# A change to a kernel

A Trainium2 kernel in Tile for eight cores. Each change is traced through the code before it is run; then its result is given, and at the end why.

## The inputs

From the reference program:

~~~python
D_MODEL = 1024
BATCH = 1
SEQ = 1024
DEPTH = 2
GRID_W = 64
CTX_LEN = 256
HEAD_DIM = 64
D_CONV = 512
CONV_K = 31
NA_HEADS = 8
NA_MAX_ROWS = 8
NA_COLS = 16
WA_HEADS = 8
WA_KV_HEADS = 2
WA_WINDOW = 128
WA_BLOCK = 128
ROPE_BASE = 10000.0
EPS = 1e-6
D_NA = NA_HEADS * HEAD_DIM
D_WA = WA_HEADS * HEAD_DIM
D_WA_KV = WA_KV_HEADS * HEAD_DIM
SPLIT_SIZES = (2 * D_CONV, D_CONV, D_NA, D_NA, D_NA, D_NA, D_WA, D_WA_KV, D_WA_KV, D_WA, 3 * D_MODEL)
D_IN = sum(SPLIT_SIZES)
SPLIT_POINTS = tuple(int(v) for v in np.cumsum(SPLIT_SIZES)[:-1])
SPLIT_STARTS = (0,) + SPLIT_POINTS
kernel_name = 'hybrid_conv_natten_swa_prefix_dit_block'
_drawn_inputs = setup_float32
def setup_float32(seed: int = 0) -> dict:
    key = jax.random.key(0)
    ks = jax.random.split(key, 24)
    L = DEPTH
    def nrm(k, shape, s):
        return jax.random.normal(k, shape, jnp.float32) * s
    return {
        'x': nrm(ks[0], (BATCH, SEQ, D_MODEL), 1.0),
        'c': nrm(ks[1], (BATCH, D_MODEL), 1.0),
        'ctx': nrm(ks[2], (BATCH, CTX_LEN, D_MODEL), 1.0),
        'c_ctx': nrm(ks[3], (D_MODEL,), 1.0),
        'norm_g': 1.0 + nrm(ks[4], (L, D_MODEL), 0.02),
        'w_ada': nrm(ks[5], (L, D_MODEL, 3 * D_MODEL), 0.5 * D_MODEL ** -0.5),
        'b_ada': nrm(ks[6], (L, 3 * D_MODEL), 0.02),
        'w_in': nrm(ks[7], (L, D_MODEL, D_IN), D_MODEL ** -0.5),
        'conv_w': nrm(ks[8], (L, CONV_K, D_CONV), CONV_K ** -0.5),
        'conv_b': nrm(ks[9], (L, D_CONV), 0.02),
        'cln_g': 1.0 + nrm(ks[10], (L, D_CONV), 0.02),
        'cln_b': nrm(ks[11], (L, D_CONV), 0.02),
        'w_proj_a': nrm(ks[12], (L, D_CONV, D_MODEL), D_CONV ** -0.5),
        'na_q_norm': 1.0 + nrm(ks[13], (L, HEAD_DIM), 0.02),
        'na_k_norm': 1.0 + nrm(ks[14], (L, HEAD_DIM), 0.02),
        'na_rpb': nrm(ks[15], (L, NA_HEADS, 2 * NA_MAX_ROWS - 1, 2 * NA_COLS - 1), 0.1),
        'w_proj_b': nrm(ks[16], (L, D_NA, D_MODEL), D_NA ** -0.5),
        'wa_q_norm': 1.0 + nrm(ks[17], (L, HEAD_DIM), 0.02),
        'wa_k_norm': 1.0 + nrm(ks[18], (L, HEAD_DIM), 0.02),
        'wa_sink': nrm(ks[19], (L, WA_HEADS), 1.0),
        'w_proj_c': nrm(ks[20], (L, D_WA, D_MODEL), D_WA ** -0.5),
        'w_o': nrm(ks[21], (L, D_MODEL, D_MODEL), D_MODEL ** -0.5),
    }
def setup_float32(seed=0):
    import zlib
    import numpy as np
    out = dict(_drawn_inputs(seed))
    spreads = {}
    factors = {'ctx': 4.247,
     'norm_g': 8.0,
     'b_ada': 5.991,
     'conv_b': 8.0,
     'cln_g': 8.0,
     'cln_b': 8.0,
     'na_q_norm': 8.0,
     'na_k_norm': 8.0,
     'na_rpb': 8.0,
     'wa_q_norm': 8.0,
     'wa_k_norm': 8.0,
     'wa_sink': 8.0}
    for name, (base, spread) in spreads.items():
        noise = np.random.default_rng([zlib.crc32(name.encode()), seed]).standard_normal(out[name].shape)
        drawn = base * np.exp(spread * noise) if base else spread * noise
        out[name] = jnp.asarray(drawn.astype(out[name].dtype))
    for name, factor in factors.items():
        out[name] = (out[name] * factor).astype(out[name].dtype)
    return out
def setup_inputs():
    return {k: jnp.asarray(v).astype(jnp.bfloat16) for k, v in setup_float32(0).items()}
~~~

## The kernel

This version passes the check below. Parts that the changes do not touch are left out, as marked.

~~~python
import contextlib
import numpy as np
import ml_dtypes
import concourse.bass as bass
from concourse import mybir
BF = mybir.dt.bfloat16
F16 = mybir.dt.float16
F32 = mybir.dt.float32
AF = mybir.ActivationFunctionType
OP = mybir.AluOpType
AX = mybir.AxisListType
ALL8 = ("core_a", "core_b", "hbm")
# ... lines 13 to 22 left out
def _tables():
    bf = ml_dtypes.bfloat16
    P = np.arange(128)
    ident = np.eye(128)
# ... lines 27 to 32 left out
    sel = np.zeros((128, 128))
# ... lines 34 to 43 left out
    cs = np.zeros((8, 128, 256), np.float32)
# ... lines 45 to 47 left out
    for c in range(8):
# ... lines 49 to 55 left out
        b0 = min(max(c - 2, 0), 3)
# ... lines 57 to 62 left out
        w0 = min(max(c - 1, 0), 5)
        kp = 128 * w0 + np.arange(384)
        wam[c][np.abs(kp[None, :] - t[:, None]) <= 128] = 0.0
    masks = np.concatenate([nam[:, :, ::-1], wam, np.zeros((8, 128, 256))], axis=2).astype(bf)
    return consts, cs, masks
def kernel(tc, ins, outs):
    nc = tc.nc
    consts_np, cs_np, masks_np = _tables()
    consts_d = nc.inline_tensor(consts_np, name="kconsts")
    cs_d = nc.inline_tensor(cs_np, name="kcossin")
    masks_d = nc.inline_tensor(masks_np, name="kmasks")
    fpad = [nc.dram_tensor(f"fpad{l}", (8, 832), BF) for l in range(2)]
    pid = nc.partition_id()
    b0 = (pid > 2) + (pid > 3) + (pid > 4)
    w0 = (pid > 1) + (pid > 2) + (pid > 3) + (pid > 4) + (pid > 5)
    nback = (pid > 0) + (pid > 1) + (pid > 5) + (pid > 6)
    RG = [list(range(8))]
    w_in = ins["w_in"]
    with contextlib.ExitStack() as es:
        pool = lambda name, bufs: es.enter_context(tc.sbuf_pool(name=name, bufs=bufs))
        one = pool("one", 1)
        wring = pool("wring", 4)
        xtp = pool("xtp", 2)
        sm = pool("sm", 2)
        pp = pool("pp", 2)
        dgp = pool("dgp", 3)
        mmp = es.enter_context(tc.psum_pool(name="mmp", bufs=3))
        spp = es.enter_context(tc.psum_pool(name="spp", bufs=2))
        ptp = es.enter_context(tc.psum_pool(name="ptp", bufs=1))
        es.enter_context(tc.manual_schedule(engines={mybir.EngineType.PE, mybir.EngineType.Pool}))
        def mmps():
            return mmp.tile([128, 512], F32, name="mm", tag="mm")
        def bigps():
            return spp.tile([128, 1024], F32, name="S", tag="S")
        def ptps(dt=F16):
            return ptp.tile([128, 1024], dt, name="ptps", tag="ptps")
        def wchunk(src):
            w = wring.tile([128, 8, 512], BF, name="w", tag="w")
            kk, n = src.shape[0] // 128, src.shape[1]
            v = w[:].rearrange("p a b -> p (a b)")[:, 0:kk * n].rearrange("p (k n) -> p k n", n=n)
            nc.sync.dma_start(out=v, in_=src.rearrange("(k p) n -> p k n", p=128))
            return v
        def broadcast(cc, i, dst, src):
            cc.remote_dma_broadcast_einops(dst, src, remote_sem=cc.sems[i], repeat="R p f -> S p R f")
            cc.wait_inc(cc.sems[i], 16, acquire=[dst])
        def rsqrt(out, src):
            n, f = src.shape[0], src.shape[1]
            v = sm.tile([128, 160], F32, name="nv")[0:n, 0:f]
            a = sm.tile([128, 160], F32, name="na")[0:n, 0:f]
            b = sm.tile([128, 160], F32, name="nb")[0:n, 0:f]
            I32 = mybir.dt.int32
            nc.vector.tensor_scalar(v, src, EPS, None, op0=OP.add)
            nc.vector.tensor_scalar(a.bitcast(I32), v.bitcast(I32), 1, None, op0=OP.logical_shift_right)
            nc.vector.tensor_scalar(b.bitcast(I32), a.bitcast(I32), -1.0, float(0x5F3759DF), op0=OP.mult, op1=OP.add)
            for it in range(2):
# ... lines 118 to 175 stand in the diff
        nc.vector.scalar_tensor_tensor(cc2[:], th[:], 1.0, cols[:, 0:16], op0=OP.add, op1=OP.mult)
        csl = one.tile([128, 8, 4], F16, name="csl")
        ccv = cc2[:].rearrange("p (s k) -> p s k", s=2)
        cslv = csl[:].rearrange("p k s -> p s k")
        nc.vector.tensor_scalar(cc2[:], cc2[:], 0.5, None, op0=OP.mult)
        nc.vector.tensor_copy(cslv[:, 0:2], ccv)
        nc.vector.tensor_tensor(cslv[:, 2:4], ccv, cslv[:, 0:2], op=OP.subtract)
        msend = one.tile([128, 2, 6], F32, name="msend")
        mall = one.tile([128, 2, 8, 6], F32, name="mall")
        mod = one.tile([128, 2, 2, 24], F32, name="mod")
        amul = one.tile([128, 2, 2, 8], F32, name="amul")
        hgate = one.tile([128, 2, 2, 8], F32, name="hgate")
        def ada(l, wada):
            mps = mmps()
            for t in range(3):
                for k in range(8):
# ... lines 192 to 217 stand in the diff
        nc.scalar.copy(xT[:, :, 128:160], ps[:, 0:256].rearrange("p (k t) -> p k t", t=32))
        def norm_stat(sq, st, k):
            nc.tensor.matmul(st[:, 0:160], o1024, sq[:, k, :], start=(k == 0), stop=(k == 7))
        sq = one.tile([128, 8, 160], BF, name="sq", tag="sq")
        nc.scalar.activation(sq[:], xT[:], AF.Square)
# ... lines 223 to 248 stand in the diff
            nc.gpsimd.tensor_tensor(bias[t % 2][:, :, 256:896], bias[t % 2][:, :, 256:896], masks[:, 0:640].unsqueeze(1).to_broadcast([128, 2, 640]), op=OP.add)
        TAPS = (16, 15)
        def build_dg(l, t, c):
            d = dgp.tile([128, 16, 128], BF, name="dg", tag="dg")
            n, a = TAPS[c], 31 * l + 16 * c
            nc.gpsimd.tensor_tensor(d[:, 0:n, :], ident.unsqueeze(1).to_broadcast([128, n, 128]),
                                    cw[:, t, a:a + n].unsqueeze(2).to_broadcast([128, n, 128]), op=OP.mult)
# ... lines 256 to 263 stand in the diff
            if not full:
                everyK = one.tile([128, 8, 800], F16, name="everyK1", tag="everyK")
                everyV = one.tile([128, 8, 800], F16, name="everyV1", tag="everyV")
                es2.close()
                cc = es2.enter_context(tc.collective(replica_groups=RG, sems=3, shared_outs=[
                    everyK[:].rearrange("p r f -> p (r f)"), everyV[:].rearrange("p r f -> p (r f)"), everyE[:, 1:9].rearrange("p r n t -> p r (n t)")]))
            rr = sm.tile([128, 160], F32, name="rr")
            rsqrt(rr[:], nst[:, 0:160])
            xn = one.tile([128, 8, 160], F32, name="xn", tag="raw")
            h = one.tile([128, 8, 160], F16, name="h")
            hd_ = xn if full else h
            if full:
                hlo = one.tile([128, 8, 160], F16, name="hlo", tag="hlo")
            for k0 in (0, 4):
                nc.vector.tensor_tensor(xn[:, k0:k0 + 4], xT[:, k0:k0 + 4], rr[:].unsqueeze(1).to_broadcast([128, 4, 160]), op=OP.mult)
                for k in range(k0, k0 + 4):
                    nc.vector.tensor_scalar(hd_[:, k, 0:128], xn[:, k, 0:128], amul[:, l, 0, k:k + 1], mod[:, l, 0, k:k + 1], op0=OP.mult, op1=OP.add)
                    nc.scalar.activation(hd_[:, k, 128:160], xn[:, k, 128:160], AF.Identity, bias=mod[:, l, 1, k:k + 1], scale=amul[:, l, 1, k:k + 1])
                    if full:
                        nc.scalar.copy(h[:, k, :], xn[:, k, :])
                        nc.vector.tensor_tensor(hlo[:, k, :], xn[:, k, :], h[:, k, :], op=OP.subtract)
# ... lines 285 to 294 left out
            def groups(n, nt):
                g = 2 if nt == 160 else 4
                return [list(range(a, min(a + g, n))) for a in range(0, n, g)]
# ... lines 298 to 300 left out
                return (one.tile([128, 8, 160], F32, name="raw", tag="raw"), one.tile([128, 8, 160], F16, name="sqa", tag="sq"))
            def norm_collect(tl, ps, t0, n, nt, gcol):
                raw, sqa = tl
# ... lines 304 to 314 left out
                hl = sm.tile([64, 160], BF, name="hl")
# ... lines 316 to 319 left out
            def norm_scale(tl, hl, nt, g):
                rb = mmps()
                for i, t in enumerate(g):
                    nc.tensor.matmul(rb[:, i * nt:(i + 1) * nt], bcm[0:64, t, :], hl[:, 0:nt], start=True, stop=True)
                rv = tl[0][:, g[0]:g[-1] + 1, 0:nt]
                nc.vector.tensor_tensor(rv, rv, v3(rb[:, 0:len(g) * nt], nt), op=OP.mult)
# ... lines 326 to 338 left out
            def to_parts(hi, lo, src):
                if full:
                    split(hi, lo, src)
                else:
                    nc.scalar.copy(hi, src)
            def wsl(nm, n=512, o=0):
                return wchunk(w_in[l, :, ST[nm] + o:ST[nm] + o + n])
            NK = 10 if full else 5
            sndK = one.tile([128, 10, 160], F16, name="sndK", tag="snd")
            sndV = one.tile([128, 5, 160], F16, name="sndV", tag="sndV")
            tk = norm_tiles()
            w = wsl("nk")
            for g in groups(4, 160):
                norm_collect(tk, gemm(w, [t * 128 for t in g], 160, True), g[0], len(g), 160, cols[:, 64 + l:65 + l])
            wkv = wsl("wkv", 256)
            norm_collect(tk, gemm(wkv, [0], 160, True), 4, 1, 160, cols[:, 68 + l:69 + l])
            w = wsl("nv")
            gs = groups(4, 160)
            nc.scalar.copy(sndV[:, 0:2, :].rearrange("p n t -> p (n t)"), gemm(w, [0, 128], 160))
            hlk = norm_rs(tk, 160, 5)
            nc.scalar.copy(sndV[:, 2:4, :].rearrange("p n t -> p (n t)"), gemm(w, [256, 384], 160))
            nc.scalar.copy(sndV[:, 4, :], gemm(wkv, [128], 160))
            broadcast(cc, 2 if full else 1, everyV[:], sndV[:].rearrange("p n t -> p (n t)"))
            wb_ = wsl("glu", 512, 512)
            wa_ = wsl("glu")
            ao = one.tile([128, 4, 160], F16, name="ao", tag="ao")
            def glu(g):
                psb = gemm(wb_, [t * 128 for t in g], NT)
                tb = sm.tile([128, 512], F32, name="tb")
                n = len(g) * NT
                nc.scalar.activation(tb[:, 0:n], psb, AF.Tanh, scale=0.5)
                psa = gemm(wa_, [t * 128 for t in g], NT)
# ... lines 371 to 376 stand in the diff
            to_parts(sndK[:, 0:4, :], sndK[:, 5:9, :], raw[:, 0:4, :])
            to_parts(sndK[:, 4, :], sndK[:, 9, :], raw[:, 4, :])
# ... lines 379 to 385 stand in the diff
            if full:
                nc.gpsimd.tensor_copy(sE[:, :, 30:62], ao[:, :, 128:160])
# ... lines 388 to 393 stand in the diff
                nc.gpsimd.tensor_copy(ax[:, :, 173:205], ao[:, :, 128:160])
# ... lines 395 to 405 stand in the diff
                    gw[bi] = wsl(("agate", "ngate", "wgate")[bi])
                ps = gemm(gw[bi], [t * 128 for t in g], NT)
                n = len(g) * NT
                tb = sm.tile([128, 512], F32, name="tb")
                nc.scalar.activation(tb[:, 0:n], ps, AF.Tanh, scale=0.5)
                nc.vector.scalar_tensor_tensor(gates[:, 4 * bi + g[0]:4 * bi + g[-1] + 1, 0:NT], v3(tb[:, 0:n], NT), 1.0, v3(ps, NT), op0=OP.add, op1=OP.mult)
            tq = norm_tiles()
            w = wsl("nq")
            for g in ggs:
                norm_collect(tq, gemm(w, [t * 128 for t in g], NT, True), g[0], len(g), NT, qg[:, 0:1])
# ... lines 416 to 435 stand in the diff
            load_bias(l, 0)
# ... lines 437 to 463 stand in the diff
            nc.vector.tensor_copy(kw[:, :, 0:4], evK[:, bass.ds(b0, 5), 0:4, 0:128])
            if full:
                nc.vector.tensor_copy(kw[:, :, 4:8], evK[:, bass.ds(b0, 5), 5:9, 0:128])
            nc.vector.tensor_copy(kww[:, :, 0], evK[:, bass.ds(w0, 3), 4, 0:128])
            if full:
                nc.vector.tensor_copy(kww[:, :, 1], evK[:, bass.ds(w0, 3), 9, 0:128])
            TW = [(0, 0), (4, 0), (0, 4)] if full else [(0, 0)]
            lf = everyE[:, bass.ds(pid, 1)].rearrange("p o n t -> p (o n) t")
            rt = everyE[:, bass.ds(pid + 2, 1)].rearrange("p o n t -> p (o n) t")
            nc.vector.tensor_copy(ax[:, :, 0:15], lf[:, :, 15:30])
            nc.vector.tensor_copy(ax[:, :, 143:158], rt[:, :, 0:15])
            if full:
                nc.vector.tensor_copy(ax[:, :, 158:173], lf[:, :, 47:62])
                nc.vector.tensor_copy(ax[:, :, 205:220], rt[:, :, 30:45])
            br = [one.tile([128, 4, 160], F16, name=f"br{i}") for i in range(3)]
            ac = one.tile([128, 4, 160], F16, name="ac", tag="ao")
            st_ = {}
            def conv(t):
                ps = mmps()
                NW = 190 if full else 128
                for a in range(31):
                    c = a // 16
                    if a % 16 == 0 and (l, t, c) not in dgs:
                        dgs[l, t, c] = build_dg(l, t, c)
                    nc.tensor.matmul(ps[:, 0:NW], dgs[l, t, c][:, a % 16, :], ax[:, t, a:a + NW], start=(a == 0), stop=(a == 30))
                cb = cols[:, 38 + 4 * l + t:39 + 4 * l + t]
                nc.scalar.activation(ac[:, t, 0:128], ps[:, 0:128], AF.Identity, bias=cb)
                if full:
                    nc.scalar.activation(ac[:, t, 128:160], ps[:, 158:190], AF.Identity, bias=cb)
            def predg(i):
                t, c = i // 2, i % 2
                if (l, t, c) not in dgs:
                    dgs[l, t, c] = build_dg(l, t, c)
            def ln_mean():
# ... lines 498 to 505 left out
            def ln_var():
# ... lines 507 to 522 left out
            def merge(j, g):
                if j not in mw:
                    mw[j] = wsl("merge", 512, 512 * j)
                ps = gemm(mw[j], [t * 128 for t in g], NT)
                nc.scalar.activation(mg[:, 4 * j + g[0]:4 * j + g[-1] + 1, 0:NT], v3(ps, NT), AF.Tanh, scale=0.5)
            mgv = mg[:].rearrange("p (b m) t -> p b m t", b=3)
            wp = {}
            def projw(b):
                if b not in wp:
                    wp[b] = wchunk(ins[("w_proj_a", "w_proj_b", "w_proj_c")[b]][l])
                return wp[b]
            def proj(m, bs):
                n = len(bs)
                ps = mmps()
                for i, bi in enumerate(bs):
                    for k in range(4):
                        nc.tensor.matmul(ps[:, i * NT:(i + 1) * NT], projw(bi)[:, k, m * 128:(m + 1) * 128], br[bi][:, k, 0:NT], start=(k == 0), stop=(k == 3))
                yt = sm.tile([128, 2, 160], F32, name="yt")
                nc.vector.scalar_tensor_tensor(yt[:, 0:n, 0:NT], mgv[:, bs[0]:bs[-1] + 1, m, 0:NT], 1.0, v3(ps[:, 0:n * NT], NT), op0=OP.add, op1=OP.mult)
                if n == 2:
                    if m == 0:
                        st_["yab"] = one.tile([128, 8, 160], F32, name="yab", tag="raw")
# ... lines 545 to 565 stand in the diff
                A = {}
                lo, n = (0, 896) if kind == 0 else (128, 640)
                nb = n // 128
                Q = qn if kind == 0 else qw
                def begin():
                    A["sums"] = sm.tile([128, 8], F32, name="sums")
                    A["nm"] = sm.tile([128, 8], F32, name="nmx")
                def scores(t):
# ... lines 574 to 576 left out
                    for part in range(3 if kind == 0 else 2):
                        for ti, (oq, ok) in enumerate(TW):
                            for e in range(2):
                                pb = slice(64 * e, 64 * e + 64)
                                q = Q[pb, oq + t, 0:128]
                                if kind == 0:
# ... lines 583 to 587 left out
                    for e in range(2):
                        hd = 2 * t + e if kind == 0 else t + 4 * e
                        sf = pp.tile([128, 896], F32, name="sf", tag="sf")
                        nm = A["nm"][:, hd:hd + 1]
# ... lines 592 to 600 left out
                def ptrans(t, e):
                    pt = ptps()
# ... lines 603 to 617 left out
                def finish():
# ... lines 619 to 621 left out
                        nc.vector.tensor_tensor(es_[:], A["nm"][:], skx[:, 0, l * 8:l * 8 + 8], op=OP.add)
# ... lines 623 to 630 left out
                def finish2():
                    pt = ptps()
# ... lines 633 to 635 left out
                def cscores(gq):
                    S = bigps()
                    for hh in range(4):
                        hd = 4 * gq + hh
                        t, e = (hd // 2, hd % 2) if kind == 0 else (hd % 4, hd // 4)
                        pb = slice(64 * e, 64 * e + 64)
                        for ti, (oq, ok) in enumerate(TW):
                            kt = (t if kind == 0 else 4) + (5 if ok else 0)
                            nc.tensor.matmul(S[32 * hh:32 * hh + 32, 0:256], Q[pb, oq + t, 128:160], evK[pb, :, kt, 128:160], start=(ti == 0), stop=(ti == 2))
                    nm = sm.tile([128, 1], F32, name="nm")
                    nc.vector.reduce_max(nm[:], S[:, 0:256], axis=AX.X, negate=True)
                    if kind == 1:
                        nc.vector.tensor_tensor(nm[:], nm[:], skx[:, 1, 16 + gq:17 + gq], op=OP.min)
                    P = pp.tile([128, 896], F16, name="P", tag="P")
                    sc = sm.tile([128, 1], F32, name="sc")
                    nc.scalar.activation(P[:, 0:256], S[:, 0:256], AF.Exp, bias=nm[:], accum_out=sc[:])
                    if kind == 1:
                        ec = sm.tile([128, 1], F32, name="ec")
                        nc.scalar.activation(ec[:], skx[:, 0, 16 + gq:17 + gq], AF.Exp, bias=nm[:])
                        nc.vector.tensor_tensor(sc[:], sc[:], ec[:], op=OP.add)
                    rc = sm.tile([128, 1], F32, name="rc")
                    nc.vector.reciprocal(rc[:], sc[:])
                    P2 = pp.tile([128, 256], F16, name="P2", tag="P2")
                    nc.vector.tensor_scalar(P2[:], P[:, 0:256], rc[:], 0.5, op0=OP.mult, op1=OP.mult)
                    A["P2", gq] = P2
                def cpv(gq):
                    if gq == 0:
                        A["Oc"] = mmps()
                    pt = ptps()
                    for b in range(2):
                        nc.tensor.transpose(pt[:, b * 128:(b + 1) * 128], A["P2", gq][:, b * 128:(b + 1) * 128], id16[:, :])
                    PT = pp.tile([128, 896], F16, name="PT", tag="PT")
                    nc.vector.tensor_copy(PT[:, 0:256], pt[:, 0:256])
                    for hh in range(4):
                        hd = 4 * gq + hh
                        for b in range(2):
                            rhs = vn[:, 5 + b, hd * 64:hd * 64 + 64] if kind == 0 else vw[:, 3 + b, gq * 64:gq * 64 + 64]
                            nc.tensor.matmul(A["Oc"][0:32, hd * 64:hd * 64 + 64], PT[:, b * 128 + 32 * hh:b * 128 + 32 * hh + 32], rhs, start=(b == 0), stop=(b == 1))
                def cfinish():
                    Onc = sm.tile([32, 512], F16, name="Onc")
                    nc.vector.tensor_copy(Onc[:], A["Oc"][0:32, :])
                    A["Onc"] = Onc
                def cfinish2():
                    pt = ptps()
                    for t in range(4):
                        nc.tensor.transpose(pt[:, t * 32:(t + 1) * 32], A["Onc"][:, t * 128:(t + 1) * 128], id16[0:32, 0:32])
# ... lines 682 to 704 stand in the diff
                fn()
                acc += wt
                while done < len(fill) and done < len(fill) * acc / tot:
                    fill[done]()
                    done += 1
            while done < len(fill):
                fill[done]()
                done += 1
            y = one.tile([128, 8, 160], F16, name="y", tag="qn")
            for m in range(8):
                proj(m, (2,))
            if full:
                xT2 = xtp.tile([128, 8, 160], F32, name="xT1", tag="xT")
                sq = one.tile([128, 8, 160], BF, name="sq", tag="sq")
# ... lines 719 to 728 stand in the diff
                for mi in range(0, 4, 2):
                    ps = mmps()
                    for i in range(2):
                        for k in range(8):
                            nc.tensor.matmul(ps[:, i * NT:(i + 1) * NT], w[:, k, (mi + i) * 128:(mi + i + 1) * 128], y[:, k, 0:NT], start=(k == 0), stop=(k == 7))
                    m0 = 4 * j + mi
                    for i in range(2):
                        m = m0 + i
                        dst = xT2 if full else xb
                        nc.vector.scalar_tensor_tensor(dst[:, m, 0:128], ps[:, i * NT:i * NT + 128], hgate[:, l, 0, m:m + 1], xT[:, m, 0:128], op0=OP.mult, op1=OP.add)
                        if full:
                            nc.vector.scalar_tensor_tensor(xT2[:, m, 128:160], ps[:, i * NT + 128:i * NT + 160], hgate[:, l, 1, m:m + 1], xT[:, m, 128:160], op0=OP.mult, op1=OP.add)
                    if full:
                        nc.scalar.activation(sq[:, m0:m0 + 2], xT2[:, m0:m0 + 2], AF.Square)
                        if prev is not None:
                            for i in range(2):
                                norm_stat(sq, nst, prev + i)
                        prev = m0
                    else:
# ... lines 748 to 758 stand in the diff
            es2.close()
~~~

## The check

Each version is built for the chip and then run in the instruction-level simulator with its race detector on. The run must end, and the outputs must be finite and agree with the reference within bounds. A version can fail by a data race, a semaphore race, a deadlock, NaN or inf, wrong values, a read of memory that it has not written, or a refusal by the build. The simulator fills memory that was never written with NaN and refuses most reads of bytes that still belong to an earlier tile. Tile gives a tile its slot at its first write; tiles of one tag take their slots in the order in which the code first writes them, while other ready work may be reordered; a deadlock over slots is found when the kernel is built.

## Change 1, to the kernel above

~~~diff
--- before.py
+++ after.py
@@ -118,58 +118,47 @@
                 nc.vector.tensor_tensor(a, b, b, op=OP.mult)
                 nc.vector.scalar_tensor_tensor(a, v, -0.5, a, op0=OP.mult, op1=OP.mult)
                 nc.vector.scalar_tensor_tensor(out if it else b, a, 1.5, b, op0=OP.add, op1=OP.mult)
+        warm = one.tile([128, 1], F32, name="warm")
+        nc.vector.memset(warm[:], 0.0)
+        nc.scalar.activation(warm[:], warm[:], AF.Tanh)
         cst = one.tile([128, 15 * 128], BF, name="cst")
-        R1a = one.tile([38, 128], BF, name="R1a")
+        Rc = one.tile([16, 128], BF, name="Rc")
+        R1a = one.tile([22, 128], BF, name="R1a")
         R1b = one.tile([32, 128], BF, name="R1b")
-        nc.sync.dma_start(out=R1a[0:8, :], in_=ins["c"][0, :].rearrange("(k p) -> k p", p=128))
-        nc.sync.dma_start(out=R1a[8:16, :], in_=ins["c_ctx"][:].rearrange("(k p) -> k p", p=128))
+        xt_in = one.tile([128, 1024], BF, name="xt_in", tag="vn")
+        cx_in = one.tile([32, 1024], BF, name="cx_in", tag="qn")
+        nc.sync.dma_start(out=Rc[0:8, :], in_=ins["c"][0, :].rearrange("(k p) -> k p", p=128))
         nc.scalar.dma_start(out=cst[:, 0:256], in_=consts_d[:, 0:256])
-        nc.scalar.dma_start(out=R1a[16:32, :], in_=ins["norm_g"][:, :].rearrange("l (k p) -> (l k) p", p=128))
-        nc.scalar.dma_start(out=R1a[32:38, :], in_=ins["b_ada"][:, :].rearrange("l (k p) -> (l k) p", p=128))
+        nc.gpsimd.dma_start(out=Rc[8:16, :], in_=ins["c_ctx"][:].rearrange("(k p) -> k p", p=128))
         def adachunk(l):
             w = wring.tile([128, 8, 512], BF, name="w", tag="w")
             nc.sync.dma_start(out=w[:, :, 0:384], in_=ins["w_ada"][l].rearrange("(k p) n -> p k n", p=128))
             return w
         wada = adachunk(0)
-        xt_in = one.tile([128, 1024], BF, name="xt_in", tag="vn")
-        cx_in = one.tile([32, 1024], BF, name="cx_in", tag="qn")
         nc.scalar.dma_start(out=xt_in[:], in_=ins["x"][0])
-        nc.scalar.dma_start(out=cx_in[:], in_=ins["ctx"][0])
-        nc.scalar.dma_start(out=cst[:, 256:1920], in_=consts_d[:, 256:1920])
+        nc.gpsimd.dma_start(out=cx_in[:], in_=ins["ctx"][0])
+        nc.scalar.dma_start(out=R1a[0:6, :], in_=ins["b_ada"][:, :].rearrange("l (k p) -> (l k) p", p=128))
+        nc.scalar.dma_start(out=R1a[6:22, :], in_=ins["norm_g"][:, :].rearrange("l (k p) -> (l k) p", p=128))
+        nc.gpsimd.dma_start(out=cst[:, 256:1920], in_=consts_d[:, 256:1920])
         ident, o1024, o512, perm, sel, ones = [cst[:, i * 128:(i + 1) * 128] for i in range(6)]
         statm = cst[:, 768:896].rearrange("p (t h) -> p t h", h=16)
         bcm = cst[:, 896:1920].rearrange("p (t c) -> p t c", c=128)
-        R2 = one.tile([62, 512], BF, name="R2", tag="sndV")
-        nc.gpsimd.dma_start(out=R2[:], in_=ins["conv_w"][:, :, :].rearrange("l t c -> (l t) c"))
-        cs = one.tile([128, 256], F32, name="cs")
-        nc.gpsimd.dma_start(out=cs[:], in_=cs_d[bass.ds(pid, 1), :, :].rearrange("o p f -> (o p) f"))
+        everyE = one.tile([128, 10, 4, 62], F16, name="everyE")
+        nc.vector.memset(everyE[:], 0.0)
         fpts = []
         for l in range(2):
             fpt = one.tile([8, 22, 64], BF, name=f"fpt{l}", tag=("kw", "mg")[l])
-            nc.gpsimd.memset(fpt[:], 0.0)
-            nc.gpsimd.dma_start(out=fpt[:, 4:19, 1:32], in_=ins["na_rpb"][l])
+            nc.vector.memset(fpt[:], 0.0)
             fpts.append(fpt)
-        everyE = one.tile([128, 10, 4, 62], F16, name="everyE")
-        nc.gpsimd.memset(everyE[:], 0.0)
-        masks = one.tile([128, 1280], BF, name="masks")
-        nc.gpsimd.dma_start(out=masks[:], in_=masks_d[bass.ds(pid, 1), :, :].rearrange("o p f -> (o p) f"))
-        sk1 = one.tile([1, 16], BF, name="sk1")
-        nc.gpsimd.dma_start(out=sk1[:], in_=ins["wa_sink"][:, :].rearrange("l h -> (l h)").unsqueeze(0))
-        sk4 = one.tile([4, 2], BF, name="sk4")
-        nc.gpsimd.dma_start(out=sk4[:], in_=ins["wa_sink"][0].rearrange("(g h) -> h g", h=4))
-        for r, nm in ((0, "conv_b"), (8, "cln_g"), (16, "cln_b")):
-            nc.scalar.dma_start(out=R1b[r:r + 8, :], in_=ins[nm][:, :].rearrange("l (k p) -> (l k) p", p=128))
-        for r, nm in ((24, "na_q_norm"), (26, "na_k_norm"), (28, "wa_q_norm"), (30, "wa_k_norm")):
-            for h in range(2):
-                nc.scalar.dma_start(out=R1b[r:r + 2, h * 64:(h + 1) * 64], in_=ins[nm][:, :])
-        cosb = cs[:, 0:128].unsqueeze(1)
-        sinb = cs[:, 128:256].unsqueeze(1)
+        bias = [one.tile([128, 2, 896], BF, name=f"bias{i}") for i in range(2)]
+        for i in range(2):
+            nc.vector.memset(bias[i][:, :, 0:256], 0.0)
         id16 = one.tile([128, 128], F16, name="id16")
         nc.vector.tensor_copy(id16[:], ident)
         cols = one.tile([128, 70], F32, name="cols")
         ps = ptps(BF)
-        nc.tensor.transpose(ps[:, 0:38], R1a[:, :], ident[0:38, 0:38])
-        nc.vector.tensor_copy(cols[:, 0:38], ps[:, 0:38])
+        nc.tensor.transpose(ps[:, 0:16], Rc[:, :], ident[0:16, 0:16])
+        nc.vector.tensor_copy(cols[:, 0:16], ps[:, 0:16])
         th = sm.tile([128, 16], F32, name="th")
         nc.scalar.activation(th[:], cols[:, 0:16], AF.Tanh, scale=0.5)
         cc2 = sm.tile([128, 16], F32, name="cc2")
@@ -192,26 +181,30 @@
                     nc.tensor.matmul(mps[:, t * 4:t * 4 + 4], wada[:, k, t * 128:(t + 1) * 128], csl[:, k, :], start=(k == 0), stop=(k == 7))
             msv = msend[:, l].rearrange("p (a s) -> p a s", s=2)
             mpv = mps[:, 0:12].rearrange("p (a s) -> p a s", s=4)
-            nc.vector.tensor_tensor(msv, mpv[:, :, 0:2], cols[:, 32 + 3 * l:35 + 3 * l].unsqueeze(2).to_broadcast([128, 3, 2]), op=OP.add)
+            nc.vector.tensor_tensor(msv, mpv[:, :, 0:2], cols[:, 16 + 3 * l:19 + 3 * l].unsqueeze(2).to_broadcast([128, 3, 2]), op=OP.add)
             nc.vector.tensor_tensor(msv, msv, mpv[:, :, 2:4], op=OP.add)
         def mods(l):
             mv = mall[:, l].rearrange("p r (t s) -> p s r t", t=3)
             for s in range(2):
                 nc.vector.tensor_copy(mod[:, l, s, :].rearrange("p (r t) -> p r t", t=3), mv[:, s])
-                nc.vector.scalar_tensor_tensor(amul[:, l, s], mod[:, l, s, 8:16], 1.0, cols[:, 16 + 8 * l:24 + 8 * l], op0=OP.add, op1=OP.mult)
+                nc.vector.scalar_tensor_tensor(amul[:, l, s], mod[:, l, s, 8:16], 1.0, cols[:, 22 + 8 * l:30 + 8 * l], op0=OP.add, op1=OP.mult)
                 nc.vector.tensor_scalar(hgate[:, l, s], mod[:, l, s, 16:24], 0.5, None, op0=OP.mult)
         everyK = one.tile([128, 8, 1600], F16, name="everyK", tag="everyK")
         everyV = one.tile([128, 8, 800], F16, name="everyV", tag="everyV")
         es2 = contextlib.ExitStack()
         cc = es2.enter_context(tc.collective(replica_groups=RG, sems=5, shared_outs=[
             mall[:, 0], everyK[:].rearrange("p r f -> p (r f)"), everyV[:].rearrange("p r f -> p (r f)"), everyE[:, 1:9].rearrange("p r n t -> p r (n t)"), mall[:, 1]]))
-        ada(0, wada)
-        broadcast(cc, 0, mall[:, 0], msend[:, 0])
         xT = xtp.tile([128, 8, 160], F32, name="xT0", tag="xT")
         ps = ptps(BF)
         for k in range(8):
             nc.tensor.transpose(ps[:, k * 128:(k + 1) * 128], xt_in[:, k * 128:(k + 1) * 128], ident)
         nc.vector.tensor_copy(xT[:, :, 0:128], ps[:].rearrange("p (k t) -> p k t", t=128))
+        pm = mmps()
+        ps = pm[:].bitcast(BF)
+        nc.tensor.transpose(ps[:, 0:22], R1a[:, :], ident[0:22, 0:22])
+        nc.vector.tensor_copy(cols[:, 16:38], ps[:, 0:22])
+        ada(0, wada)
+        broadcast(cc, 0, mall[:, 0], msend[:, 0])
         ps = ptps(BF)
         for k in range(8):
             nc.tensor.transpose(ps[:, k * 32:(k + 1) * 32], cx_in[:, k * 128:(k + 1) * 128], ident[0:32, 0:32])
@@ -223,26 +216,45 @@
         nst = mmps()
         for k in range(8):
             norm_stat(sq, nst, k)
+        for r, nm in ((24, "na_q_norm"), (26, "na_k_norm"), (28, "wa_q_norm"), (30, "wa_k_norm")):
+            nc.gpsimd.dma_start(out=R1b[r:r + 2, :].rearrange("p (h d) -> p h d", h=2), in_=ins[nm][:, :].unsqueeze(1).to_broadcast([2, 2, 64]))
+        for r, nm in ((0, "conv_b"), (8, "cln_g"), (16, "cln_b")):
+            nc.gpsimd.dma_start(out=R1b[r:r + 8, :], in_=ins[nm][:, :].rearrange("l (k p) -> (l k) p", p=128))
+        cs = one.tile([128, 256], F32, name="cs")
+        nc.gpsimd.dma_start(out=cs[:], in_=cs_d[bass.ds(pid, 1), :, :].rearrange("o p f -> (o p) f"))
+        cosb = cs[:, 0:128].unsqueeze(1)
+        sinb = cs[:, 128:256].unsqueeze(1)
+        sk1 = one.tile([1, 16], BF, name="sk1")
+        sk4 = one.tile([4, 2], BF, name="sk4")
+        R2 = one.tile([62, 512], BF, name="R2", tag="sndV")
+        nc.gpsimd.dma_start(out=R2[:], in_=ins["conv_w"][:, :, :].rearrange("l t c -> (l t) c"))
+        for l in range(2):
+            nc.gpsimd.dma_start(out=fpts[l][:, 4:19, 1:32], in_=ins["na_rpb"][l])
+        nc.gpsimd.dma_start(out=sk1[:], in_=ins["wa_sink"][:, :].rearrange("l h -> (l h)").unsqueeze(0))
+        nc.gpsimd.dma_start(out=sk4[:], in_=ins["wa_sink"][0].rearrange("(g h) -> h g", h=4))
+        masks = one.tile([128, 1280], BF, name="masks")
+        nc.gpsimd.dma_start(out=masks[:], in_=masks_d[bass.ds(pid, 1), :, :].rearrange("o p f -> (o p) f"))
         ps = ptps(BF)
-        for t in range(4):
-            nc.tensor.transpose(ps[:, t * 62:(t + 1) * 62], R2[:, t * 128:(t + 1) * 128], ident[0:62, 0:62])
-        nc.tensor.transpose(ps[:, 248:280], R1b[:, :], ident[0:32, 0:32])
+        nc.tensor.transpose(ps[:, 0:32], R1b[:, :], ident[0:32, 0:32])
+        nc.vector.tensor_copy(cols[:, 38:70], ps[:, 0:32])
         cw = one.tile([128, 4, 62], BF, name="cw")
-        nc.vector.tensor_scalar(cw[:].rearrange("p t a -> p (t a)"), ps[:, 0:248], 0.5, None, op0=OP.mult)
-        nc.vector.tensor_copy(cols[:, 38:70], ps[:, 248:280])
-        mps = mmps()
-        nc.tensor.matmul(mps[:, 0:16], ones[0:1, :], sk1[:], start=True, stop=True)
-        nc.tensor.matmul(mps[:, 16:18], sel[0:4, :], sk4[:], start=True, stop=True)
         skx = one.tile([128, 2, 18], F32, name="skx")
-        nc.vector.tensor_copy(skx[:, 0], mps[:, 0:18])
-        nc.vector.tensor_scalar(skx[:, 1], mps[:, 0:18], -1.0, None, op0=OP.mult)
-        for l in range(2):
-            fpr = one.tile([8, 22, 64], BF, name=f"fpr{l}", tag=("snd", "hlo")[l])
-            nc.vector.tensor_copy(fpr[:], fpts[l][:, ::-1, ::-1])
-            nc.gpsimd.dma_start(out=fpad[l][:, :].rearrange("h (a b) -> h a b", b=64), in_=fpr[:, bass.ds(nback * 2, 13), :])
-        bias = [one.tile([128, 2, 896], BF, name=f"bias{i}") for i in range(2)]
-        for i in range(2):
-            nc.gpsimd.memset(bias[i][:, :, 0:256], 0.0)
+        def taps():
+            ps = ptps(BF)
+            for t in range(4):
+                nc.tensor.transpose(ps[:, t * 62:(t + 1) * 62], R2[:, t * 128:(t + 1) * 128], ident[0:62, 0:62])
+            nc.vector.tensor_scalar(cw[:].rearrange("p t a -> p (t a)"), ps[:, 0:248], 0.5, None, op0=OP.mult)
+            mps = mmps()
+            nc.tensor.matmul(mps[:, 0:16], ones[0:1, :], sk1[:], start=True, stop=True)
+            nc.tensor.matmul(mps[:, 16:18], sel[0:4, :], sk4[:], start=True, stop=True)
+            nc.vector.tensor_copy(skx[:, 0], mps[:, 0:18])
+            nc.vector.tensor_scalar(skx[:, 1], mps[:, 0:18], -1.0, None, op0=OP.mult)
+            for l in range(2):
+                fpr = one.tile([8, 22, 64], BF, name=f"fpr{l}", tag=("qw", "gates")[l])
+                nc.vector.tensor_copy(fpr[:], fpts[l][:, ::-1, ::-1])
+                nc.gpsimd.dma_start(out=fpad[l][:, :].rearrange("h (a b) -> h a b", b=64), in_=fpr[:, bass.ds(nback * 2, 13), :])
+            for i in range(3):
+                dgs[0, i // 2, i % 2] = build_dg(0, i // 2, i % 2)
         def load_bias(l, t):
             src = bass.AP(tensor=fpad[l], offset=48 + 1664 * t, ap=[[1, 128], [832, 2], [1, 640]])
             nc.sync.dma_start(out=bias[t % 2][:, :, 256:896], in_=src)
@@ -256,8 +268,6 @@
             return d
         mods(0)
         dgs = {}
-        for i in range(2):
-            dgs[0, 0, i] = build_dg(0, 0, i)
         for l in range(2):
             full = l == 0
             NT = 160 if full else 128
@@ -371,6 +381,8 @@
                 nc.vector.scalar_tensor_tensor(ao[:, g[0]:g[-1] + 1, 0:NT], v3(tb[:, 0:n], NT), 1.0, v3(psa, NT), op0=OP.add, op1=OP.mult)
             ggs = groups(4, NT)
             glu(ggs[0])
+            if full:
+                taps()
             for g in groups(5, 160):
                 norm_scale(tk, hlk, 160, g)
             raw = tk[0]
@@ -379,7 +391,6 @@
             for g in ggs[1:]:
                 glu(g)
             rope(raw[:, 4:5, 0:128], sndK[:, 4:5, 0:128], sndK[:, 9:10, 0:128], 1)
-            broadcast(cc, 1 if full else 0, everyK[:], sndK[:, 0:NK].rearrange("p n t -> p (n t)"))
             sE = one.tile([128, 4, 62], F16, name="sE")
             nc.gpsimd.tensor_copy(sE[:, :, 0:15], ao[:, :, 0:15])
             nc.gpsimd.tensor_copy(sE[:, :, 15:30], ao[:, :, 113:128])
@@ -388,6 +399,7 @@
             else:
                 nc.gpsimd.memset(sE[:, :, 30:62], 0.0)
             broadcast(cc, 3 if full else 2, everyE[:, 1:9].rearrange("p r n t -> p r (n t)"), sE[:].rearrange("p n t -> p (n t)"))
+            broadcast(cc, 1 if full else 0, everyK[:], sndK[:, 0:NK].rearrange("p n t -> p (n t)"))
             ax = one.tile([128, 4, 220], F16, name="ax")
             nc.gpsimd.tensor_copy(ax[:, :, 15:143], ao[:, :, 0:128])
             if full:
@@ -395,11 +407,11 @@
             evK = everyK[:].rearrange("p r (n t) -> p r n t", t=160)
             evV = everyV[:].rearrange("p r (n t) -> p r n t", t=160)
             qn = one.tile([128, 8, 160], F16, name="qn", tag="qn")
-            qw = one.tile([128, 8, 160], F16, name="qw")
+            qw = one.tile([128, 8, 160], F16, name="qw", tag="qw")
             qg = one.tile([128, 2], F32, name="qg")
             nc.vector.tensor_scalar(qg[:, 0:1], cols[:, 62 + l:63 + l], 0.125, None, op0=OP.mult)
             nc.vector.tensor_scalar(qg[:, 1:2], cols[:, 66 + l:67 + l], 0.125, None, op0=OP.mult)
-            gates = one.tile([128, 12, 160], F16, name="gates")
+            gates = one.tile([128, 12, 160], F16, name="gates", tag="gates")
             gw = {}
             def gate(bi, g):
                 if bi not in gw:
@@ -416,20 +428,7 @@
             w = wsl("wq")
             for g in ggs:
                 norm_collect(tq, gemm(w, [(64 * t, 256 + 64 * t) for t in g], NT, True), 4 + g[0], len(g), NT, qg[:, 1:2])
-            for g in ggs[:1]:
-                gate(0, g)
             hlq = norm_rs(tq, NT, 8)
-            for g in ggs[1:]:
-                gate(0, g)
-            for g in ggs[:1]:
-                gate(1, g)
-            raw = tq[0]
-            for g in groups(8, NT):
-                norm_scale(tq, hlq, NT, g)
-            to_parts(qw[:, 0:4, 0:NT], qw[:, 4:8, 0:NT], raw[:, 4:8, 0:NT])
-            to_parts(qn[:, 0:4, 0:NT], qn[:, 4:8, 0:NT], raw[:, 0:4, 0:NT])
-            for g in ggs[1:]:
-                gate(1, g)
             vc = one.tile([128, 5, 256], F16, name="vc", tag="hlo")
             for i in range(5):
                 nc.gpsimd.tensor_copy(vc[:, i, :].rearrange("p (r t) -> p r t", t=32), evV[:, :, i, 128:160])
@@ -437,27 +436,32 @@
             load_bias(l, 1)
             vn = one.tile([128, 7, 512], F16, name="vn", tag="vn")
             vw = one.tile([128, 5, 128], F16, name="vw")
-            def vtrans(b):
-                ps = ptps()
-                if b == 7:
-                    for i in range(5):
-                        src = evV[:, bass.ds(w0 + i, 1), 4, 0:128].rearrange("p o t -> p (o t)") if i < 3 else vc[:, 4, (i - 3) * 128:(i - 2) * 128]
-                        nc.tensor.transpose(ps[:, i * 128:(i + 1) * 128], src, id16[:, :])
-                    nc.vector.tensor_copy(vw[:].rearrange("p b c -> p (b c)"), ps[:, 0:640])
-                    return
-                nb = min(2, 7 - b)
-                for bb in range(nb):
-                    for t in range(4):
-                        i = b + bb
-                        src = evV[:, bass.ds(b0 + i, 1), t, 0:128].rearrange("p o t -> p (o t)") if i < 5 else vc[:, t, (i - 5) * 128:(i - 4) * 128]
-                        nc.tensor.transpose(ps[:, (bb * 4 + t) * 128:(bb * 4 + t + 1) * 128], src, id16[:, :])
-                dst = vn[:, b:b + nb, :].rearrange("p b c -> p (b c)")
-                if b % 4:
-                    nc.scalar.copy(dst, ps[:, 0:nb * 512])
+            blocks = []
+            for i in range(7):
+                for t in range(4):
+                    blocks.append(evV[:, bass.ds(b0 + i, 1), t, 0:128].rearrange("p o t -> p (o t)") if i < 5 else vc[:, t, (i - 5) * 128:(i - 4) * 128])
+            vnf = vn[:].rearrange("p b c -> p (b c)")
+            for q0 in range(0, 28, 8):
+                if q0 % 16 == 0:
+                    pv16 = spp.tile([128, 2048], F16, name="S16", tag="S")
+                o = (q0 % 16) * 128
+                n = min(8, 28 - q0)
+                for i in range(n):
+                    nc.tensor.transpose(pv16[:, o + i * 128:o + (i + 1) * 128], blocks[q0 + i], id16[:, :])
+                if q0 % 16:
+                    nc.scalar.copy(vnf[:, q0 * 128:(q0 + n) * 128], pv16[:, o:o + n * 128])
                 else:
-                    nc.vector.tensor_copy(dst, ps[:, 0:nb * 512])
-            for b in (0, 2, 4, 6, 7):
-                vtrans(b)
+                    nc.vector.tensor_copy(vnf[:, q0 * 128:(q0 + n) * 128], pv16[:, o:o + n * 128])
+            ps = ptps()
+            for i in range(5):
+                src = evV[:, bass.ds(w0 + i, 1), 4, 0:128].rearrange("p o t -> p (o t)") if i < 3 else vc[:, 4, (i - 3) * 128:(i - 2) * 128]
+                nc.tensor.transpose(ps[:, i * 128:(i + 1) * 128], src, id16[:, :])
+            nc.vector.tensor_copy(vw[:].rearrange("p b c -> p (b c)"), ps[:, 0:640])
+            raw = tq[0]
+            for g in groups(8, NT):
+                norm_scale(tq, hlq, NT, g)
+            to_parts(qw[:, 0:4, 0:NT], qw[:, 4:8, 0:NT], raw[:, 4:8, 0:NT])
+            to_parts(qn[:, 0:4, 0:NT], qn[:, 4:8, 0:NT], raw[:, 0:4, 0:NT])
             rope(raw[:, 4:8, 0:128], qw[:, 0:4, 0:128], qw[:, 4:8, 0:128], 4)
             kw = one.tile([128, 5, 8, 128], F16, name="kw", tag="kw")
             kww = one.tile([128, 3, 2, 128], F16, name="kww")
@@ -545,21 +549,18 @@
                     nc.gpsimd.tensor_tensor(st_["yab"][:, m, 0:NT], yt[:, 0, 0:NT], yt[:, 1, 0:NT], op=OP.add)
                 else:
                     nc.vector.tensor_tensor(y[:, m, 0:NT], yt[:, 0, 0:NT], st_["yab"][:, m, 0:NT], op=OP.add)
-            fill = [lambda: conv(0), lambda: predg(2), lambda: predg(3)]
-            fill += [(lambda g=g: merge(0, g)) for g in ggs] + [lambda: conv(1), lambda: predg(4), lambda: predg(5)]
-            fill += [(lambda g=g: merge(1, g)) for g in ggs] + [lambda: conv(2), lambda: predg(6), lambda: predg(7)]
-            fill += [(lambda g=g: merge(2, g)) for g in ggs] + [lambda: conv(3)]
-            fill += [(lambda g=g: merge(3, g)) for g in ggs] + [ln_mean]
-            fill += [(lambda g=g: gate(2, g)) for g in ggs[:1]] + [ln_var]
-            fill += [(lambda g=g: gate(2, g)) for g in ggs[1:]]
-            fill += [(lambda g=g, j=j: merge(j, g)) for j in (4, 5) for g in ggs]
+            fg = [[0, 1], [2, 3]]
+            G = lambda bi: [(lambda g=g: gate(bi, g)) for g in fg]
+            M = lambda j: [(lambda g=g: merge(j, g)) for g in fg]
+            fill = [lambda: conv(0)] + G(0) + G(1) + [lambda: (conv(1), predg(3), predg(4), predg(5))] + M(0) + M(1)
+            fill += [lambda: (conv(2), predg(6), predg(7))] + M(2) + M(3) + [lambda: conv(3)] + G(2) + [ln_mean] + M(4) + [ln_var] + M(5)
             if full:
                 def ada1():
                     ada(1, adachunk(1))
                     broadcast(cc, 4, mall[:, 1], msend[:, 1])
-                    mods(1)
+                    for i in range(3):
+                        dgs[1, i // 2, i % 2] = build_dg(1, i // 2, i % 2)
                 fill += [ada1]
-            npre = len(fill)
             fill += [(lambda m=m: proj(m, (0, 1))) for m in range(8)]
             steps = []
             def attn(kind):
@@ -682,23 +683,23 @@
                     nc.vector.tensor_tensor(br[1 + kind][:, :, 128:160], v3(pt[:, 0:128], 32), gates[:, 4 + 4 * kind:8 + 4 * kind, 128:160], op=OP.mult)
                 out = [(lambda: scores(0), 2)]
                 for t in range(1, 5):
-                    out.append(((lambda t=t: scores(t)) if t < 4 else ((lambda: cscores(0)) if full else (lambda: None)), 0))
+                    if t < 4:
+                        out.append((lambda t=t: scores(t), 0))
                     out.append((lambda t=t: ptrans(t - 1, 0), 1))
                     out.append((lambda t=t: ptrans(t - 1, 1), 0))
                     out.append((lambda t=t: pv(t - 1, 0), 1))
                     out.append((lambda t=t: pv(t - 1, 1), 0))
-                out.append((finish, 1))
-                if full:
-                    out.append((lambda: cscores(1), 0))
-                    out.append((finish2, 1))
-                    out.append((lambda: cpv(0), 1))
-                    out.append((lambda: cpv(1), 0))
-                    out.append((cfinish, 1))
-                    out.append((cfinish2, 0))
-                else:
-                    out.append((finish2, 0))
-                return out
-            sched = attn(0) + attn(1)
+                out.append((finish, 2 if kind else 1))
+                ctx_ = dict(s0=lambda: cscores(0), s1=lambda: cscores(1), p0=lambda: cpv(0), p1=lambda: cpv(1), f=cfinish, f2=cfinish2)
+                return out, finish2, ctx_
+            A0, F0, C0 = attn(0)
+            A1, F1, C1 = attn(1)
+            if full:
+                mid = [(C0["s0"], 0), (C0["s1"], 1), (F0, 1), (C0["p0"], 1), (C0["p1"], 0), (C0["f"], 0), (C1["s0"], 0), (C1["s1"], 1), (C0["f2"], 1),
+                       (C1["p0"], 1), (C1["p1"], 0), (C1["f"], 0), A1[0], (C1["f2"], 0)]
+                sched = A0 + mid + A1[1:] + [(F1, 0)]
+            else:
+                sched = A0 + [A1[0], (F0, 1)] + A1[1:] + [(F1, 0)]
             tot = sum(wt for _, wt in sched)
             done = acc = 0
             for fn, wt in sched:
@@ -719,10 +720,12 @@
                 nst = mmps()
             else:
                 xb = one.tile([128, 8, 128], BF, name="xb", tag="hlo")
-                so = one.tile([128, 2, 512], BF, name="so", tag="snd")
-                fin = [one.tile([128, 8, 512], BF, name=f"fin{i}", tag=("everyK", "everyV")[i]) for i in range(2)]
+                so = one.tile([128, 4, 256], BF, name="so", tag="snd")
+                fin01 = one.tile([128, 2, 8, 256], BF, name="fin01", tag="everyK")
+                fin23 = one.tile([128, 2, 8, 256], BF, name="fin23", tag="everyV")
+                fin = [fin01[:, 0], fin01[:, 1], fin23[:, 0], fin23[:, 1]]
                 es2.close()
-                cc = es2.enter_context(tc.collective(replica_groups=RG, sems=2, shared_outs=[f[:] for f in fin]))
+                cc = es2.enter_context(tc.collective(replica_groups=RG, sems=4, shared_outs=[f.rearrange("p r f -> p (r f)") for f in fin]))
             prev = None
             for j in range(2):
                 w = wchunk(ins["w_o"][l, :, 512 * j:512 * (j + 1)])
@@ -748,11 +751,12 @@
                         pt = ptps(BF)
                         for i in range(2):
                             nc.tensor.transpose(pt[:, i * 128:(i + 1) * 128], xb[:, m0 + i, :], ident)
-                        nc.scalar.copy(so[:, j, mi * 128:mi * 128 + 256], pt[:, 0:256])
-                if not full:
-                    broadcast(cc, j, fin[j][:], so[:, j, :])
-                    nc.sync.dma_start(out=outs[0][0][:, 512 * j:512 * (j + 1)].rearrange("(r p) f -> p r f", p=128), in_=fin[j][:])
-            if full:
+                        pc = 2 * j + mi // 2
+                        nc.scalar.copy(so[:, pc, :], pt[:, 0:256])
+                        broadcast(cc, pc, fin[pc], so[:, pc, :])
+                        nc.sync.dma_start(out=outs[0][0][:, 256 * pc:256 * (pc + 1)].rearrange("(r p) f -> p r f", p=128), in_=fin[pc])
+            if full:
+                mods(1)
                 for i in range(2):
                     norm_stat(sq, nst, 6 + i)
                 xT = xT2
~~~

### Trace

1. The diff's hunks in order.
   - Setup: a `warm` tile. `c`/`c_ctx` move to `Rc` and `b_ada`/`norm_g` to a 22-row `R1a`. The loads change queues, memsets move to VectorE, and the `R2`, `cs`, `fpt`, `sk1`, `sk4`, `masks` and `R1b` loads move down.
   - `ada`/`mods`: column indices become 16+3l and 22+8l. `ada(0)` moves after the xT transposes, and `pm` is a bitcast mm bank.
   - After `nst`: the moved loads, the R1b transpose, and a new closure `taps()` that holds the R2 transposes, `cw`, `skx`, the `fpr` copies (tags `qw`, `gates`) and three `build_dg` calls.
   - Layer body: `taps()` is called after `glu(ggs[0])`. The everyK broadcast goes after the everyE one. `qw` and `gates` get explicit tags. The gates leave the q section, and the V transposes use `S16` in tag `S`.
   - Fill/sched: the lists are reordered, `mods(1)` moves, and the context steps are interleaved.
   - Output: four pieces, `fin01`/`fin23`, and four collective semaphores.

2. Column indices. `R1a[0:6]` holds b_ada and `R1a[6:22]` holds norm_g. The transpose gives `cols[:, 16:38]`, so b_ada sits at 16 to 21 and norm_g at 22 to 37. `ada` reads 16+3l to 19+3l, which is 16:19 and 19:22. `mods` reads 22:30 and 30:38. `cols[:, 0:16]` comes from `Rc`, whose rows 0:8 and 8:16 are both loaded. The indices agree.

3. `pm`. It is one 2 KiB bank of F32, and its bitcast to BF gives 1024 columns, of which 22 are written by a transpose of 22 rows and read by VectorE. The count is even, the step is one and the output starts at column 0, on a 4-byte boundary, which the Trainium skill's PSUM page says places each transposed 2-byte element correctly. It closes.

4. `S16`. [128, 2048] F16 is 4096 bytes, the same as `S` at 1024 F32, which is two banks. The first trips are q0=0 (o=0, n=8), q0=8 (o=1024, n=8) and q0=16 (new tile, o=0). The last is q0=24 (o=1024, n=4), ending at column 1536. VectorE evacuates the first bank and ScalarE the second. PSUM use is 3 mm banks, 2x2 S banks and 1 ptps bank, 8 in all.

5. `dgp` has 3 buffers. `taps` builds (0,0,0), (0,0,1) and (0,1,0). conv(0) frees two, then conv(1) builds (0,1,1) in turn, and `predg(3)` finds it in `dgs`. The layer-1 builds in `ada1` come after conv(3) in `fill`. The ring turns in order.

6. Moved readers and tag sharing. `R2` is declared with `tag="sndV"` in pool `one`, which has one buffer per tag. It is first written by the gpsimd DMA of `conv_w`. In the old code its readers, four transposes, stood before the layer loop. Now they stand in `taps()`: `nc.tensor.transpose(ps[:, t * 62:(t + 1) * 62], R2[:, t * 128:(t + 1) * 128], ...)`. Where is `taps()` called, relative to the first write of `sndV`?

7. Order of the layer-0 lines that matter:
   - `sndV = one.tile([128, 5, 160], F16, name="sndV", tag="sndV")`
   - `nc.scalar.copy(sndV[:, 0:2, :]..., gemm(w, [0, 128], 160))`
   - `hlk = norm_rs(tk, 160, 5)`
   - `nc.scalar.copy(sndV[:, 2:4, :]..., gemm(w, [256, 384], 160))`
   - `nc.scalar.copy(sndV[:, 4, :], gemm(wkv, [128], 160))`
   - `broadcast(cc, 2 ..., everyV[:], sndV...)`
   - `glu(ggs[0])`
   - `if full: taps()`

   So `sndV` asks for its slot at the first ScalarE copy, while R2 owns the only slot of the tag. R2 gives it up only after its last accessor, transpose t=3 in `taps()`, has run.

8. Can those R2 transposes run before the sndV copies? PE is in `manual_schedule`, so its instructions keep the code's order. On PE, before the R2 transposes, stand the three V gemms and then the two gemms of `glu(ggs[0])`. Each V gemm's PSUM result is evacuated only by a copy into `sndV`, and all three copies wait for the slot. The body of `gemm` is left out. A result of two 160-column F32 blocks is 1280 bytes, and the ring suited to that is `mmp` with 3 buffers.

9. The run by hand. V gemm [0,128] takes an mm slot, held because its copy waits for R2. Any slot `norm_rs` takes is drained by other engines. Gemm [256,384] takes a second held slot, and gemm wkv [128] a third. All 3 are now held. `glu` asks for `psb`, a fourth result, and needs a release. The release needs a `sndV` copy, the copy needs R2's slot, and that needs the R2 transposes, which stand behind `psb` in PE order. The cycle is closed: psb, mm slot, sndV copy, R2, transposes, psb. If `gemm` drew from the two-buffer `spp` it would jam one result earlier.

10. Could reordering escape it? Only engines outside the manual list may be reordered, and ScalarE has nothing else that frees those banks. The tag order is also fixed: R2 is written first by its DMA, sndV second. R2 cannot be handed out early, since its release depends on every accessor, `taps()` included. Moving the tanh of `glu` ahead does not help, because its input `psb` has not been produced.

11. The neighbouring tags, for contrast. `fpr0` and `fpr1` left `snd`/`hlo` for `qw`/`gates`, whose layer-0 tiles are written after `taps()`, so they queue behind it cleanly. `fpt0` (`kw`) is read in `taps()`, before `kw` is written. `fpt1` has tag `mg`; the declaration of `mg` is in a left-out line, but its printed writes are in `merge`, a fill step after `taps()`. `sndK` uses `snd` and is written after `taps()`, and no earlier tile remains in that tag. `xt_in` (`vn`) and `cx_in` (`qn`) are read in setup. Only R2 was left on a tag whose next tile is written ahead of R2's readers.

12. Output pieces. `fin01` is 2x8x256 BF = 8192 bytes in `everyK`'s slot, and `fin23` is the same in `everyV`'s (8x800 F16, 12800 bytes). `pc` = 2j + mi//2 runs 0, 1, 2, 3 and indexes four semaphores. The indices agree. `mods(1)` follows the layer-0 fill that broadcasts `mall[:, 1]`.

13. Weighing. Columns, banks, rings and output pieces trace through. The R2/sndV slot cycle does not depend on timing: with PE in program order it stands on every schedule. The build should find the cycle over slots before anything is simulated, ahead of any possible race or value fault. The forecast is a deadlock.

Verdict before the run: it deadlocks (chance of passing: 4 in 100).

### Result

The version deadlocked.

~~~text
concourse.bass_interp.DeadlockException: Deadlock detected!
Tile hl_2597 (needed by I-2598, InstMemset from kernel.py::326) is waiting for a slot of tag 'hl' (without tag= or offset=, a tile's tag is its name) of pool 'sm' (bufs=2); all of that tag's slots are held by hl_463, hl_872.
Tile qg_2736 (needed by I-2737, InstTensorScalarPtr from kernel.py::412) is waiting for a slot of tag 'qg' (without tag= or offset=, a tile's tag is its name) of pool 'one' (bufs=1); all of that tag's slots are held by qg_636.
Tile sndV_328 (needed by I-443, InstTensorCopy from kernel.py::367) is waiting for a slot of tag 'sndV' (without tag= or offset=, a tile's tag is its name) of pool 'one' (bufs=1); all of that tag's slots are held by R2_258.
Tile mm_502 (needed by I-503, InstMatmult from kernel.py::303) is waiting for a slot of tag 'mm' (without tag= or offset=, a tile's tag is its name) of pool 'mmp' (bufs=3); all of that tag's slots are held by mm_426, mm_467, mm_485.
Tile w_1039 (needed by I-1040, InstDMACopy from kernel.py::103) is waiting for a slot of tag 'w' (without tag= or offset=, a tile's tag is its name) of pool 'wring' (bufs=4); all of that tag's slots are held by w_497, w_499, w_642, w_714.
If the tiles on a line above must be live at the same time, raise bufs= for their tag or give some of them another tag.
Core 0, ins I-495, InstRemoteDMABroadcastHostgenTriggerAnt from kernel.py::106 deadlocked waiting for instruction I-484, InstTensorCopy from kernel.py::369 to complete in instruction I-495
Core 0, ins I-495, InstRemoteDMABroadcastHostgenTriggerAnt from kernel.py::106 deadlocked waiting for instruction I-494, InstTensorCopy from kernel.py::370 to complete in instruction I-495
Core 0, ins I-495, InstRemoteDMABroadcastHostgenTriggerAnt from kernel.py::106 deadlocked waiting for instruction I-443, InstTensorCopy from kernel.py::367 to complete in instruction I-495
[cut]
~~~

## Trying a fix

Step 9 found this cycle: `sndV_328` (I-443, line 367) waits for `R2_258`, and `mm_502` (line 303) waits behind `mm_426`, `mm_467`, `mm_485`. R2 needs a slot free before its load and wanted only after `taps()`; `vn` supplies it without new space.

~~~diff
--- before.py
+++ after.py
@@ -227,5 +227,5 @@
         sk1 = one.tile([1, 16], BF, name="sk1")
         sk4 = one.tile([4, 2], BF, name="sk4")
-        R2 = one.tile([62, 512], BF, name="R2", tag="sndV")
+        R2 = one.tile([62, 512], BF, name="R2", tag="vn")
         nc.gpsimd.dma_start(out=R2[:], in_=ins["conv_w"][:, :, :].rearrange("l t c -> (l t) c"))
         for l in range(2):
~~~

`xt_in` is last read by transposes that stand before R2's load and need nothing from it, and `vn` is first written after `taps()`. R2's 1024 bytes fit in the 7168 of `vn`. The `sndV` copies then free their mm banks and `psb` can follow. The interleaved context steps and four output pieces trace through, but no run has simulated them, so a hidden race or a wrong value remains the main risk. Chance of passing: 86 in 100.

The patched version passed the check.

The passing run confirms that the two tiles ahead of and behind `R2` in `vn` leave room for its load and its reads, and that no second fault was hidden; the patched version was not run on a chip. The patch cures the fault and keeps every part of the change. The `conv_w` load, and Pool work queued behind it, waits for the readers of `xt_in`.

## Why change 1 failed

Tiles of one tag take a slot in the order in which the code first writes them, as the check's text says. A one-slot tag passes on only after its holder's last reader, because Tile releases a tile after all its accessors. PE keeps the code's order under `manual_schedule`, so a reader behind a stalled matmul cannot overtake it. Before the change the R2 transposes stood ahead of the layer loop, which made the shared tag harmless.

On a chip. The build stops while the instructions are being ordered, so no program exists and nothing reaches a chip.

The trace in hindsight. The forecast was right, and steps 6 to 9 decided it. Step 4's counts hold when they are worked out again: the four trips, the last ending at column 1536, and the eight PSUM banks.

Step 11's "Only R2 was left on a tag whose next tile is written ahead of R2's readers" is borne out by the patched version, which moves R2 alone to another tag and passes.

Steps 8 and 9 rested on the left-out `gemm`, guessing that its results use `mmp`; the message settles that with its `mm` line. The doubt about `mg` in step 11 is not tested by this stop; the patched version kept `fpt1` there and passed.

To carry over. When a change moves a tile's last readers later, follow its tag to the next tile first written in that slot, and check that no engine kept in code order must get past that write's stalled inputs before it reaches the moved readers.
